# Start of the expert pipeline reordered: second token block's transpose and split moved earlier, and the first activation transposes folded into the next item's up-projection

A Trainium2 kernel in raw Bass, reviewed for correctness before it was run.

## The reference

~~~python
import math
import jax, jax.numpy as jnp
from jax import lax
import numpy as np
D_MODEL = 1024
BATCH = 1
SEQ = 512
DEPTH = 1
GRID_W = 64
CTX_LEN = 256
RET_HEADS = 4
RET_DK = D_MODEL // RET_HEADS
RET_DV = 2 * D_MODEL // RET_HEADS
RET_CHUNK = 128
DIFF_DH = 64
DIFF_HEADS = D_MODEL // (2 * DIFF_DH)
DIFF_DV = 2 * DIFF_DH
Q_BLOCK = 128
N_EXPERTS = 32
TOP_K = 4
D_FF = D_MODEL
SWIGLU_LIMIT = 7.0
SWIGLU_ALPHA = 1.702
MOE_BLOCK = 128
ROPE_BASE = 10000.0
EPS = 1e-6
RET_QK_W = RET_HEADS * RET_DK
RET_V_W = RET_HEADS * RET_DV
DIFF_QK_W = DIFF_HEADS * 2 * DIFF_DH
DIFF_V_W = DIFF_HEADS * DIFF_DV
IN_SPLITS = (RET_QK_W, RET_QK_W, RET_V_W, RET_V_W, DIFF_QK_W, DIFF_QK_W, DIFF_V_W, D_MODEL, D_MODEL)
IN_COLS = sum(IN_SPLITS)
kernel_name = "hybrid_retention_diffattn_moe_dit_block"
def _rmsnorm(x, g):
    xf = x.astype(jnp.float32)
    y = xf * lax.rsqrt(jnp.mean(xf * xf, axis=-1, keepdims=True) + EPS)
    return (y * g.astype(jnp.float32)).astype(x.dtype)
def _modulate(h, shift, scale):
    return h * (1.0 + scale) + shift
def _rope_axis(x, pos):
    half = x.shape[-1] // 2
    inv = ROPE_BASE ** (-jnp.arange(half, dtype=jnp.float32) / half)
    ang = pos.astype(jnp.float32)[:, None] * inv[None, :]
    cos, sin = jnp.cos(ang), jnp.sin(ang)
    x1 = x[..., :half].astype(jnp.float32)
    x2 = x[..., half:].astype(jnp.float32)
    return jnp.concatenate([x1 * cos - x2 * sin, x1 * sin + x2 * cos], axis=-1).astype(x.dtype)
def _rope_2d(x, row, col):
    d2 = x.shape[-1] // 2
    return jnp.concatenate([_rope_axis(x[..., :d2], row), _rope_axis(x[..., d2:], col)], axis=-1)
def _project(h, w_in):
    p = h @ w_in
    return jnp.split(p, np.cumsum(IN_SPLITS)[:-1].tolist(), axis=-1)
def _ret_heads(t, d):
    b, l, _ = t.shape
    return t.reshape(b, l, RET_HEADS, d).transpose(0, 2, 1, 3).astype(jnp.float32)
def _retention_scan(q, k, v, log_gamma, s0):
    b, h, l, _ = q.shape
    dv = v.shape[-1]
    n = l // RET_CHUNK
    def chunks(t):
        return t.reshape(b, h, n, RET_CHUNK, t.shape[-1]).transpose(2, 0, 1, 3, 4)
    j = jnp.arange(RET_CHUNK, dtype=jnp.float32)
    diff = j[:, None] - j[None, :]
    lg = log_gamma.astype(jnp.float32)
    decay_in = jnp.where(diff >= 0, jnp.exp(lg[:, None, None] * jnp.maximum(diff, 0.0)), 0.0)
    q_decay = jnp.exp(lg[:, None] * (j + 1.0))[:, :, None]
    k_decay = jnp.exp(lg[:, None] * (RET_CHUNK - 1.0 - j))[:, :, None]
    chunk_decay = jnp.exp(lg * RET_CHUNK)[:, None, None]
    def step(s, qkv):
        qc, kc, vc = qkv
        inner = jnp.einsum('bhid,bhjd->bhij', qc, kc) * decay_in
        o = jnp.einsum('bhij,bhjv->bhiv', inner, vc) + jnp.einsum('bhid,bhdv->bhiv', qc * q_decay, s)
        s = chunk_decay * s + jnp.einsum('bhjd,bhjv->bhdv', kc * k_decay, vc)
        return s, o
    s_fin, o = lax.scan(step, s0, (chunks(q), chunks(k), chunks(v)))
    return o.transpose(1, 2, 0, 3, 4).reshape(b, h, l, dv), s_fin
def _retention_bidir(q, k, v, log_g_fwd, log_g_bwd, s0_fwd, s0_bwd):
    o_f, s_f = _retention_scan(q, k, v, log_g_fwd, s0_fwd)
    flip = lambda t: t[:, :, ::-1]
    o_b, s_b = _retention_scan(flip(q), flip(k), flip(v), log_g_bwd, s0_bwd)
    return o_f + flip(o_b), s_f, s_b
def _diff_qk(t, g, row, col):
    b, l, _ = t.shape
    t = _rmsnorm(t.reshape(b, l, DIFF_HEADS, 2, DIFF_DH), g).transpose(0, 2, 3, 1, 4)
    if row is not None:
        t = _rope_2d(t, row, col)
    return t[:, :, 0], t[:, :, 1]
def _diff_attend(q1, q2, k1, k2, v, lam):
    scale = DIFF_DH ** -0.5
    s1 = jnp.einsum('bhqd,bhkd->bhqk', q1, k1).astype(jnp.float32) * scale
    s2 = jnp.einsum('bhqd,bhkd->bhqk', q2, k2).astype(jnp.float32) * scale
    a = jax.nn.softmax(s1, axis=-1) - lam * jax.nn.softmax(s2, axis=-1)
    return jnp.einsum('bhqk,bhkv->bhqv', a.astype(v.dtype), v)
def _diff_attend_blocks(q1, q2, k1, k2, v, lam):
    b, h, l, dh = q1.shape
    nb = l // Q_BLOCK
    blk = lambda t: t.reshape(b, h, nb, Q_BLOCK, dh).transpose(2, 0, 1, 3, 4)
    o = lax.map(lambda qq: _diff_attend(qq[0], qq[1], k1, k2, v, lam), (blk(q1), blk(q2)))
    return o.transpose(1, 2, 0, 3, 4).reshape(b, h, l, v.shape[-1])
def _moe(h, router_w, router_b, w1, b1, w2, b2):
    b, l, d = h.shape
    xt = h.reshape(-1, d)
    t = xt.shape[0]
    logits = (xt @ router_w + router_b).astype(jnp.float32)
    top_val, top_idx = lax.top_k(logits, TOP_K)
    gate = jax.nn.softmax(top_val, axis=-1)
    p = t * TOP_K
    expert_flat = top_idx.reshape(-1)
    order = jnp.argsort(expert_flat)
    sorted_e = expert_flat[order]
    counts = jnp.bincount(expert_flat, length=N_EXPERTS)
    padded = (counts + MOE_BLOCK - 1) // MOE_BLOCK * MOE_BLOCK
    pad_end = jnp.cumsum(padded)
    pad_start = pad_end - padded
    cnt_start = jnp.cumsum(counts) - counts
    dest = pad_start[sorted_e] + jnp.arange(p, dtype=jnp.int32) - cnt_start[sorted_e]
    n_blocks = -(-p // MOE_BLOCK) + N_EXPERTS
    rows = n_blocks * MOE_BLOCK
    row_tok = jnp.full((rows,), t, dtype=jnp.int32).at[dest].set((order // TOP_K).astype(jnp.int32))
    row_gate = jnp.zeros((rows,), jnp.float32).at[dest].set(gate.reshape(-1)[order])
    block_e = jnp.minimum(jnp.searchsorted(pad_end, jnp.arange(n_blocks) * MOE_BLOCK, side='right'),
                          N_EXPERTS - 1)
    x_pad = jnp.concatenate([xt, jnp.zeros((1, d), xt.dtype)], axis=0)
    xb = x_pad[row_tok].reshape(n_blocks, MOE_BLOCK, d)
    def expert_block(args):
        xblk, e = args
        hh = xblk @ w1[e] + b1[e]
        glu = jnp.minimum(hh[:, :D_FF], SWIGLU_LIMIT)
        lin = jnp.clip(hh[:, D_FF:], -SWIGLU_LIMIT, SWIGLU_LIMIT)
        act = glu * jax.nn.sigmoid(SWIGLU_ALPHA * glu) * (lin + 1.0)
        return act @ w2[e] + b2[e]
    yb = lax.map(expert_block, (xb, block_e)).reshape(rows, d)
    y = jax.ops.segment_sum(yb * row_gate[:, None].astype(yb.dtype), row_tok, num_segments=t + 1)[:t]
    return y.reshape(b, l, d)
def _layer(x, ctx, c, c_ctx, row, col, layer_idx, need_ctx_out,
           norm1_g, norm2_g, w_mod, b_mod, w_in, ret_decay_logit, ret_norm_g,
           diff_q_norm_g, diff_k_norm_g, diff_lambda, diff_norm_g,
           w_br_ret, w_br_diff, w_out, router_w, router_b, exp_w1, exp_b1, exp_w2, exp_b2):
    b, l, d = x.shape
    mod_l = (jax.nn.silu(c) @ w_mod + b_mod)[:, None, :]
    mod_c = (jax.nn.silu(c_ctx) @ w_mod + b_mod)[None, None, :]
    sh_a, sc_a, g_a, sh_f, sc_f, g_f = jnp.split(mod_l, 6, axis=-1)
    csh_a, csc_a, cg_a, csh_f, csc_f, cg_f = jnp.split(mod_c, 6, axis=-1)
    hl = _modulate(_rmsnorm(x, norm1_g), sh_a, sc_a)
    hc = _modulate(_rmsnorm(ctx, norm1_g), csh_a, csc_a)
    rq, rk, rv, rg, dq, dk, dv, ga, gb = _project(hl, w_in)
    crq, crk, crv, crg, cdq, cdk, cdv, cga, cgb = _project(hc, w_in)
    log_g = jax.nn.log_sigmoid(ret_decay_logit.astype(jnp.float32))
    qs = RET_DK ** -0.5
    lq = _rope_2d(_ret_heads(rq, RET_DK) * qs, row, col)
    lk = _rope_2d(_ret_heads(rk, RET_DK), row, col)
    lv = _ret_heads(rv, RET_DV)
    cq = _ret_heads(crq, RET_DK) * qs
    ck = _ret_heads(crk, RET_DK)
    cv = _ret_heads(crv, RET_DV)
    s0 = jnp.zeros((b, RET_HEADS, RET_DK, RET_DV), jnp.float32)
    ret_c, s_f, s_b = _retention_bidir(cq, ck, cv, log_g[0], log_g[1], s0, s0)
    ret_l, _, _ = _retention_bidir(lq, lk, lv, log_g[0], log_g[1], s_f, s_b)
    def ret_branch(o, gate):
        y = _rmsnorm(o, ret_norm_g[:, None, :])
        y = y.transpose(0, 2, 1, 3).reshape(o.shape[0], o.shape[2], RET_V_W).astype(gate.dtype)
        return (y * jax.nn.silu(gate)) @ w_br_ret
    lambda_init = 0.8 - 0.6 * math.exp(-0.3 * layer_idx)
    lp = diff_lambda.astype(jnp.float32)
    lam = jnp.exp(jnp.sum(lp[0] * lp[1])) - jnp.exp(jnp.sum(lp[2] * lp[3])) + lambda_init
    lq1, lq2 = _diff_qk(dq, diff_q_norm_g, row, col)
    lk1, lk2 = _diff_qk(dk, diff_k_norm_g, row, col)
    cq1, cq2 = _diff_qk(cdq, diff_q_norm_g, None, None)
    ck1, ck2 = _diff_qk(cdk, diff_k_norm_g, None, None)
    lvd = dv.reshape(b, l, DIFF_HEADS, DIFF_DV).transpose(0, 2, 1, 3)
    cvd = cdv.reshape(b, ctx.shape[1], DIFF_HEADS, DIFF_DV).transpose(0, 2, 1, 3)
    k1_all = jnp.concatenate([ck1, lk1], axis=2)
    k2_all = jnp.concatenate([ck2, lk2], axis=2)
    v_all = jnp.concatenate([cvd, lvd], axis=2)
    diff_l = _diff_attend_blocks(lq1, lq2, k1_all, k2_all, v_all, lam)
    def diff_branch(o):
        y = _rmsnorm(o, diff_norm_g) * (1.0 - lambda_init)
        y = y.transpose(0, 2, 1, 3).reshape(o.shape[0], o.shape[2], DIFF_V_W)
        return y @ w_br_diff
    def merge(yr, yd, gate_r, gate_d):
        return (jax.nn.sigmoid(gate_r) * yr + jax.nn.sigmoid(gate_d) * yd) @ w_out
    x_new = x + g_a * merge(ret_branch(ret_l, rg), diff_branch(diff_l), ga, gb)
    x_new = x_new + g_f * _moe(_modulate(_rmsnorm(x_new, norm2_g), sh_f, sc_f),
                               router_w, router_b, exp_w1, exp_b1, exp_w2, exp_b2)
    if need_ctx_out:
        diff_c = _diff_attend(cq1, cq2, ck1, ck2, cvd, lam)
        ctx = ctx + cg_a * merge(ret_branch(ret_c, crg), diff_branch(diff_c), cga, cgb)
        ctx = ctx + cg_f * _moe(_modulate(_rmsnorm(ctx, norm2_g), csh_f, csc_f),
                                router_w, router_b, exp_w1, exp_b1, exp_w2, exp_b2)
    return x_new, ctx
def setup_inputs(seed: int = 0) -> dict:
    key = jax.random.key(seed)
    ks = jax.random.split(key, 32)
    f32 = jnp.float32
    nrm = lambda k, shape, s: jax.random.normal(k, shape, f32) * s
    decay_base = jnp.asarray(np.log(2.0 ** (5 + np.arange(RET_HEADS)) - 1.0), f32)
    return {
        "x": nrm(ks[0], (BATCH, SEQ, D_MODEL), 1.0),
        "c": nrm(ks[1], (BATCH, D_MODEL), 1.0),
        "ctx": nrm(ks[2], (BATCH, CTX_LEN, D_MODEL), 1.0),
        "c_ctx": nrm(ks[3], (D_MODEL,), 1.0),
        "norm1_g": 1.0 + nrm(ks[4], (DEPTH, D_MODEL), 0.1),
        "norm2_g": 1.0 + nrm(ks[5], (DEPTH, D_MODEL), 0.1),
        "w_mod": nrm(ks[6], (DEPTH, D_MODEL, 6 * D_MODEL), 0.5 * D_MODEL ** -0.5),
        "b_mod": nrm(ks[7], (DEPTH, 6 * D_MODEL), 0.02),
        "w_in": nrm(ks[8], (DEPTH, D_MODEL, IN_COLS), D_MODEL ** -0.5),
        "ret_decay_logit": decay_base[None, None, :] + nrm(ks[9], (DEPTH, 2, RET_HEADS), 0.1),
        "ret_norm_g": 1.0 + nrm(ks[10], (DEPTH, RET_HEADS, RET_DV), 0.1),
        "diff_q_norm_g": 1.0 + nrm(ks[11], (DEPTH, DIFF_DH), 0.1),
        "diff_k_norm_g": 1.0 + nrm(ks[12], (DEPTH, DIFF_DH), 0.1),
        "diff_lambda": nrm(ks[13], (DEPTH, 4, DIFF_DH), 0.1),
        "diff_norm_g": 1.0 + nrm(ks[14], (DEPTH, DIFF_DV), 0.1),
        "w_br_ret": nrm(ks[15], (DEPTH, RET_V_W, D_MODEL), RET_V_W ** -0.5),
        "w_br_diff": nrm(ks[16], (DEPTH, DIFF_V_W, D_MODEL), DIFF_V_W ** -0.5),
        "w_out": nrm(ks[17], (DEPTH, D_MODEL, D_MODEL), D_MODEL ** -0.5),
        "router_w": nrm(ks[18], (DEPTH, D_MODEL, N_EXPERTS), D_MODEL ** -0.5),
        "router_b": nrm(ks[19], (DEPTH, N_EXPERTS), 0.01),
        "exp_w1": nrm(ks[20], (DEPTH, N_EXPERTS, D_MODEL, 2 * D_FF), D_MODEL ** -0.5),
        "exp_b1": nrm(ks[21], (DEPTH, N_EXPERTS, 2 * D_FF), 0.02),
        "exp_w2": nrm(ks[22], (DEPTH, N_EXPERTS, D_FF, D_MODEL), D_FF ** -0.5),
        "exp_b2": nrm(ks[23], (DEPTH, N_EXPERTS, D_MODEL), 0.02),
    }
def reference(x, c, ctx, c_ctx, norm1_g, norm2_g, w_mod, b_mod, w_in, ret_decay_logit, ret_norm_g,
              diff_q_norm_g, diff_k_norm_g, diff_lambda, diff_norm_g, w_br_ret, w_br_diff, w_out,
              router_w, router_b, exp_w1, exp_b1, exp_w2, exp_b2):
    n_tok = x.shape[1]
    ROWS = n_tok // GRID_W
    row = jnp.repeat(jnp.arange(ROWS, dtype=jnp.int32), GRID_W)
    col = jnp.tile(jnp.arange(GRID_W, dtype=jnp.int32), ROWS)
    for i in range(DEPTH):
        x, ctx = _layer(x, ctx, c, c_ctx, row, col, i, i < DEPTH - 1,
                        norm1_g[i], norm2_g[i], w_mod[i], b_mod[i], w_in[i], ret_decay_logit[i], ret_norm_g[i],
                        diff_q_norm_g[i], diff_k_norm_g[i], diff_lambda[i], diff_norm_g[i],
                        w_br_ret[i], w_br_diff[i], w_out[i], router_w[i], router_b[i],
                        exp_w1[i], exp_b1[i], exp_w2[i], exp_b2[i])
    return x
_drawn_inputs = setup_inputs
def setup_inputs(seed=0):
    import zlib
    import numpy as np
    out = dict(_drawn_inputs(seed))
    spreads = {}
    factors = {'ret_norm_g': 3.147,
     'diff_q_norm_g': 5.822,
     'diff_k_norm_g': 6.012,
     'diff_lambda': 8.0,
     'diff_norm_g': 2.776,
     'router_b': 4.099,
     'exp_b1': 8.0,
     'exp_b2': 8.0}
    for name, (base, spread) in spreads.items():
        noise = np.random.default_rng([zlib.crc32(name.encode()), seed]).standard_normal(out[name].shape)
        drawn = base * np.exp(spread * noise) if base else spread * noise
        out[name] = __import__('jax').numpy.asarray(drawn.astype(out[name].dtype))
    for name, factor in factors.items():
        out[name] = (out[name] * factor).astype(out[name].dtype)
    return out
~~~

## The kernel before

This version passed the check below.

Parts that the change does not touch are left out, as marked.

~~~python
import math
from contextlib import ExitStack
import concourse.bass as bass
from concourse import mybir
F32 = mybir.dt.float32
F32R = mybir.dt.float32r
BF16 = mybir.dt.bfloat16
I32 = mybir.dt.int32
U32 = mybir.dt.uint32
ALU = mybir.AluOpType
ACT = mybir.ActivationFunctionType
AX = mybir.AxisListType
P = 128
D = 1024
KC = D // P
L = 512
LT = L // P
C = 256
CT = C // P
T = L + C
TT = T // P
COL = 512
KH = 4
NRAW = 2
RSLOTS = 4
NSPL = 2
ERAW = 6
ESPL = 4
AHEAD = 3
RET_HEADS = 4
DK = D // RET_HEADS
DV = 2 * D // RET_HEADS
GRID_W = 64
GRID_H = L // GRID_W
DH = 64
HG = 4
GROUPS = 2
N_EXPERTS = 32
TOP_K = 4
LIMIT = 7.0
ALPHA = 1.702
GLU_TOP = ALPHA * LIMIT / (1.0 + math.exp(-ALPHA * LIMIT))
EPS = 1e-6
LAMBDA_INIT = 0.2
MAX_BLOCKS = L * TOP_K // P - 1 + N_EXPERTS
OVER = MAX_BLOCKS - N_EXPERTS
ITEMS = MAX_BLOCKS + 2
RQ, RK, RV, RG, DQ, DKK, DVV, GA, GB = 0, 1024, 2048, 4096, 6144, 7168, 8192, 9216, 10240
MOD_N = 8
MOD_SLOTS = 4
MOD_COLS = (0, 2, 1, 3)
RET0 = 0
RET = (RET0, 0, 0)
HEAD_N = 8
PIECES = 4
DIFF0 = RET0 + HEAD_N * RET_HEADS
DIFF = (DIFF0, 0, 0)
Q_AT, GA_AT, K_AT, GB_AT = (-2, 10), 2, (6, 14), 18
V_AT, FILL_AT, BR_AT, NEXT_AT = ((K_AT[0] + d, K_AT[1] + d) for d in (2, 4, 6, 8))
# ... lines 60 to 63 left out
FIRST = 8
C_ID = 0
C_TRI = C_ID + P
C_WIN = C_TRI + P
WIN = 2 * L - P
C_ROPE_R = C_WIN + WIN
C_ROPE_D = C_ROPE_R + 2 * GRID_H + 2 * GRID_W
C_IOTA = C_ROPE_D + LT * 2 * DH
C_TOK = C_IOTA + N_EXPERTS
C_THR = C_TOK + LT
C_CODE = C_THR + 1
C_EXP = C_CODE + 1
C_EYE3 = C_EXP + 1
N_CONST = C_EYE3 + N_EXPERTS
A_WORDS = 17920
A_XT, A_X, A_SQ, A_MOD, A_BMOD = 0, 6144, 12288, 13824, 15872
A_RAWQK = 0
A_QT, A_KT, A_V, A_GATE, A_DEC, A_TMP = 3072, 4096, 5632, 8704, 10752, 12288
A_ACC = A_WORDS - 4096
A_PROB = 0
A_AT = 3072
A_OY, A_DV, A_DQT, A_DKT = 4608, 5632, 8704, 10752
A_ACC2 = 0
A_XN = 4096
A_GFB, A_GAB, A_A2B, A_SH2B = 8192, 9216, 10240, 11264
A_H2T = 0
A_HT = 12288
A_BSRC = 2048
A_GAP = 13312
A_RT = 15872
A_EW = 10240
A_PICK, A_SLOTS = 14336, 15360
A_XG, A_Y, A_GS, A_TH, A_AC = 0, 1024, 2048, 3072, 9216
MOD_A = 2 * D // COL
V_BANKS = (5, 6, 7, 0, 1, 2)
G_BANKS = (3, 4, 5, 6)
QK_BANKS = (1, 2, 3, 4)
# ... lines 101 to 104 left out
Q_BANKS = ((1, 2, 3, 4), (5, 6, 0, 7))
K_BANKS = ((5, 6, 7, 0, 1, 2), (5, 6, 7, 0, 1, 2))
TURN_BANKS = ((3, 4), (3, 4))
GA_BANKS = (5, 6, 7, 0, 1, 2, 3, 4)
GB_BANKS = (5, 6, 0, 7, 4, 5, 6, 7)
V_SEQ = ((3, 4, 5, 0, 1, 2), (3, 4, 5, 0, 1, 2))
DONE_HEADS = 8 * RET_HEADS
DONE_Q, DONE_K, DONE_V = ((DONE_HEADS + a, DONE_HEADS + b) for a, b in ((0, 13), (3, 16), (8, 21)))
DONE_OUT = DONE_HEADS + 26
OUT_PART = ((0, 1), (0, 0), (1, 0), (1, 1))
OUT_RAW = (2, 0, 1, 3)
# ... lines 116 to 119 left out
TURN_CUTS = ((COL, T), (0, COL))
def at(i, per, k):
    return i * per + k
def chunk(i, j):
    return j if isinstance(i, int) and i == 0 else i * MOE_N - (MOE_N - FIRST) + j
def rounds(i, j):
    first = (j if isinstance(i, int) and i == 0 else j - (MOE_N - FIRST)) % ERAW
    before = (first < MOD_SLOTS) + (first + MOD_SLOTS < MOD_N) + (first in OUT_RAW[::3])
    if isinstance(i, int) and i == 0:
        return before + j // ERAW
    return i * (MOE_N // ERAW) + before + (j - (MOE_N - FIRST)) // ERAW
def act_bank(i, hf):
    return 6 + hf if isinstance(i, int) and i == 0 else hf
def raw_slot(i, j):
    return j % ERAW if isinstance(i, int) and i == 0 else (j - (MOE_N - FIRST)) % ERAW
class Steps:
    def __init__(self, eng, sem, base=0):
# ... lines 137 to 140 left out
    def wait(self):
        self.eng.wait_ge(self.sem, self.base + self.k)
def extra_blocks(eng, n_items, item):
    some = N_EXPERTS + 3
    with eng.Fori(N_EXPERTS, some) as i:
        with eng.If(i < n_items):
            item(i)
    with eng.If(some < n_items):
        with eng.Fori(some, MAX_BLOCKS) as i:
            with eng.If(i < n_items):
                item(i)
def build(nc, a, scratch):
    mod_d, h2_d, list_d, acc_d, accr_d = scratch
    ctx = ExitStack()
    with ctx:
        def sb(name, shape, dt=F32):
            return ctx.enter_context(nc.sbuf_tensor(name, shape, dt))
        def sem(name):
            return ctx.enter_context(nc.semaphore(name))
# ... lines 160 to 197 left out
        ps = ctx.enter_context(nc.psum_tensor("ps", [P, 8, 512], F32))
# ... lines 199 to 215 left out
        e_lo = sem("e_lo")
        e_used = sem("e_used")
        dve_pre = sem("dve_pre")
        pool_pre = sem("pool_pre")
# ... lines 220 to 320 left out
        pool_tick = sem("pool_tick")
        gathered = sem("gathered")
        xt_turned = sem("xt_turned")
        xt_hi = sem("xt_hi")
# ... lines 325 to 418 left out
        def _(sp):
            def load(src, base, per, i, j, cols=COL):
                m = base - RET0 + j - NRAW + 1
                if isinstance(i, int) and per * i + base - RET0 + j < NRAW:
                    if per * i + base - RET0 + j:
                        sp.wait_ge(mod_used, MOD_SLOTS + 1)
# ... lines 425 to 527 left out
            def one(e):
                return slice(e, e + 1) if isinstance(e, int) else bass.ds(e, 1)
            def load_w1(e, i, j):
                if isinstance(i, int) and i == 0 and j < RSLOTS:
                    sp.wait_ge(hi_made, OUT0 - RET0 + OUT_RAW.index(j) + 1)
                    sp.wait_ge(lo_made, OUT0 - RET0 + OUT_RAW.index(j) + 1)
                elif not isinstance(i, int) or j >= ERAW:
                    sp.wait_ge(e_lo, chunk(i, j) - ERAW + 1)
                sp.dma_start(e_raw[raw_slot(i, j)], a["exp_w1"][one(e), j * P:(j + 1) * P, :].rearrange(
                    "o p n -> p (o n)")).then_inc(e_loaded[raw_slot(i, j)], 16)
            def load_w2(e, i, j, k):
                sp.wait_ge(e_lo, chunk(i, j) - ERAW + 1)
                sp.dma_start(e_raw[raw_slot(i, j)].rearrange("p (a n) -> p a n", a=2),
                             a["exp_w2"][one(e), k * 2 * P:(k + 1) * 2 * P, :].rearrange(
# ... lines 542 to 551 left out
            sp.wait_ge(first_ready, 1)
            sp.wait_ge(gathered, 16)
            for j in range(RSLOTS - 1, ERAW):
                load_w1(0, 0, j)
            for t in range(LT):
                sp.dma_start(a["out"][t * P:(t + 1) * P, :], F(A_XN, LT, D)[:, t, :]).then_inc(stored, 16)
            for j in range(ERAW, FIRST):
                load_w1(0, 0, j)
            with sp.Fori(1, N_EXPERTS) as i:
                for j in range(FIRST):
                    load_w1(i, i, j)
                for k in range(MOE_N - FIRST):
                    load_w2(i - 1, i, FIRST + k, k)
            sp.wait_ge(items_ready, 1)
            n_items = sp.value_load(count_i[0:1, 0:1], min_val=N_EXPERTS, max_val=MAX_BLOCKS)
            def extra(i):
                e = sp.value_load(items_i[0:1, bass.ds(i + ITEMS, 1)], min_val=0, max_val=N_EXPERTS - 1)
                e0 = sp.value_load(items_i[0:1, bass.ds(i + ITEMS - 1, 1)], min_val=0, max_val=N_EXPERTS - 1)
                for j in range(FIRST):
                    load_w1(e, i, j)
                for k in range(MOE_N - FIRST):
                    load_w2(e0, i, FIRST + k, k)
            extra_blocks(sp, n_items, extra)
            end = sp.value_load(count_i[0:1, 1:2], min_val=N_EXPERTS - 1, max_val=MAX_BLOCKS - 1)
            e_end = sp.value_load(items_i[0:1, bass.ds(end + ITEMS, 1)], min_val=0, max_val=N_EXPERTS - 1)
            for k in range(MOE_N - FIRST):
                load_w2(e_end, end + 1, k, k)
            sp.wait_ge(last_added, 16)
            sp.wait_ge(stored, 16 * LT)
        @block.gpsimd
        def _(pool):
# ... lines 583 to 625 left out
            pool.dma_start(h2_d[L:L + P, :], F(A_ACC, D)).then_inc(s_init, 16)
            with pool.Fori(0, RET_HEADS) as h:
                pool.wait_ge(o_sq, at(h, LT, LT))
                rstd(ss[:, 0:LT], LT, DV, Steps(pool, pool_r, h)).then_inc(o_rstd, 1)
            PD = LT + TT + LT
            with pool.Fori(0, GROUPS) as g:
                for t in range(LT + TT):
                    sq = F(A_AT, 3, 512)[:, 2, :]
# ... lines 634 to 664 left out
            def gather(rows):
                pool.indirect_dma_start(F(A_XG, D), None, h2_d,
                                        bass.IndirectOffsetOnAxis(ap=rows, axis=0),
                                        bounds_check=L - 1, oob_is_err=False).then_inc(gathered, 16)
            firsti = first[:, :, :].bitcast(I32)
            for t in range(LT - 1):
# ... lines 671 to 681 left out
            pool.wait_ge(xt_turned, 2)
            pool.wait_ge(gathered, 16)
            gather(firsti[:, 1, 0:1])
            pool.wait_ge(listed, 16 * LT * TOP_K)
# ... lines 686 to 694 left out
            def next_gather(i, code2):
                pool.wait_ge(xt_turned, i * 2 + 4)
                pool.wait_ge(gathered, i * 16 + 32)
                hold()
                pool.tensor_copy(nxt[:, :], listsb[:, bass.ds(code2, 1), :].rearrange(
# ... lines 700 to 703 left out
            def scatter(i):
# ... lines 705 to 710 left out
                hold()
            def item(i):
                code = pool.value_load(items_i[0:1, bass.ds(i, 1)], min_val=0, max_val=4 * N_EXPERTS - 1)
                e1 = pool.value_load(items_i[0:1, bass.ds(i + ITEMS + 1, 1)], min_val=0, max_val=N_EXPERTS - 1)
# ... lines 715 to 729 left out
            pool.wait_ge(acc_init, 16 * LT)
            with pool.Fori(1, N_EXPERTS) as i:
                item(i)
            extra_blocks(pool, n_items, item)
            pool.wait_ge(gathered, n_items * 16 + 32)
            hold()
            pool.wait_ge(y_out, n_items + 1)
# ... lines 737 to 741 left out
        def _(act):
            def hi(base, per, i, j):
                s = j % NRAW
                if not (isinstance(i, int) and per * i + base + j - RET0 < NSPL):
                    act.wait_ge(w_used, at(i, per, base - RET0 + j - NSPL + 1))
                act.wait_ge(raw_loaded[s], at(i, 16 * per // NRAW, 16 * (base // NRAW + j // NRAW + 1)))
# ... lines 748 to 789 left out
            NQ, NU = LT + TT, LT * HG
# ... lines 791 to 1004 left out
            def hi_e(i, j):
                if isinstance(i, int) and i == 0 and j < ESPL:
                    act.wait_ge(tile_done, DONE_OUT + 2 * LT)
                else:
                    act.wait_ge(e_used, chunk(i, j) - ESPL + 1)
                s = raw_slot(i, j)
                act.wait_ge(e_loaded[s], rounds(i, j) * 16 + 16)
                act.activation(e_whi[j % ESPL], e_raw[s], ACT.Copy).then_inc(e_hi, 1)
            xthi = yhi[:, 0:2, :].rearrange("p a (k n) -> p (a k) n", n=P)
            acthi = ylo[:, 0:2, :].rearrange("p a (k n) -> p (a k) n", n=P)
            def x_high(n):
                for q in range(2):
                    act.wait_ge(xt_turned, n * 2 + q + 1)
                    act.activation(xthi[:, 4 * q:4 * q + 4, :], ps[:, q, :].rearrange("p (c n) -> p c n", c=4),
                                   ACT.Copy).then_inc(xt_hi, 1)
            def glu(i):
                act.wait_ge(e_used, chunk(i, FIRST - 1) + 1)
                act.activation(F(A_GS, D), psf[:, 2 * COL:4 * COL], ACT.Silu, scale=ALPHA).then_inc(glu_done, 1)
            def act_high(i):
                for hf in range(2):
                    act.wait_ge(act_turned, i * 2 + hf + 1)
                    act.activation(acthi[:, 4 * hf:4 * hf + 4, :], ps[:, act_bank(i, hf), :].rearrange("p (c n) -> p c n", c=4),
                                   ACT.Copy, scale=1.0 / ALPHA).then_inc(act_hi, 1)
            def item(i):
                for j in range(AHEAD, ESPL):
                    hi_e(i, j)
                if isinstance(i, int):
                    act.sem_inc(y_out, 1)
                act_high(i - 1)
                for j in range(ESPL, MOE_N - 1):
                    hi_e(i, j)
                glu(i)
                hi_e(i, MOE_N - 1)
                x_high(i + 1)
                for j in range(AHEAD):
                    hi_e(i + 1, j)
            row_squares(0)
            row_squares(1)
            x_columns(0, 0)
            x_columns(0, 1)
            gate_exp(0)
            x_columns(1, 0)
            x_columns(1, 1)
            row_squares(2)
            gate_exp(1)
            x_columns(2, 0)
            x_columns(2, 1)
            gate_exp(2)
            x_columns(3, 0)
            row_squares(3)
            x_columns(3, 1)
            gate_exp(3)
            hi_e(0, 0)
            hi_e(0, 1)
            act.wait_ge(b_loaded, 64)
            bsrc = F(A_BSRC, D)
            act.activation(bsrc[64:128, :], bsrc[64:128, :], ACT.Identity, bias=ones[64:128, 0:1]).then_inc(bias_hi, 1)
            act.wait_ge(bias_hi, 1)
            for q in range(2):
                act.activation(bias[q], bsrc[:, q * COL:(q + 1) * COL], ACT.Copy).then_inc(bias_hi, 1)
            hi_e(0, 2)
            hi_e(0, 3)
            x_high(0)
            act.wait_ge(b2_scaled, 1)
            act.activation(b23[0:32, :], b2, ACT.Copy).then_inc(gb_hi, 1)
            act.activation(b23[64:96, :], b2, ACT.Copy).then_inc(gb_hi, 1)
            act.wait_ge(route_step, 5)
            act.activation(dense3[0:32, :], ps[0:N_EXPERTS, 7, :], ACT.Copy).then_inc(gb_hi, 1)
            act.activation(dense3[32:64, :], ps[0:N_EXPERTS, 7, :], ACT.Copy).then_inc(gb_hi, 1)
            def bias_out(t):
                if t == 2:
                    act.wait_ge(stored, 16 * LT)
                act.wait_ge(gb_done, t + 1)
                if t == 0:
                    act.wait_ge(n2_sq, LT)
                for c in range(2):
                    act.activation(bias_rows[t][:, c * COL:(c + 1) * COL], ps[:, 6 + c, :],
                                   ACT.Copy).then_inc(gb_out, 1)
            for j in range(ESPL, FIRST - 1):
                hi_e(0, j)
            bias_out(0)
            hi_e(0, FIRST - 1)
            for t in range(1, LT):
                bias_out(t)
                if t < LT - 1:
                    hi_e(1, t - 1)
            act.activation(junk32[:, 0:1], ones[:, 0:1], ACT.Silu)
            glu(0)
            x_high(1)
            for j in range(LT - 2, AHEAD):
                hi_e(1, j)
            item(1)
            with act.Fori(2, N_EXPERTS) as i:
                item(i)
            act.wait_ge(items_ready, 1)
            n_items = act.value_load(count_i[0:1, 0:1], min_val=N_EXPERTS, max_val=MAX_BLOCKS)
            extra_blocks(act, n_items, item)
            end = act.value_load(count_i[0:1, 1:2], min_val=N_EXPERTS - 1, max_val=MAX_BLOCKS - 1)
            act_high(end)
            for j in range(AHEAD, ESPL):
                hi_e(end + 1, j)
        @block.vector
        def _(dve):
            V = nc.vector
            st = Steps(dve, dve_pre)
            def lo(base, per, i, j):
                s = j % NRAW
                dve.wait_ge(hi_made, at(i, per, base - RET0 + j + 1))
                dve.wait_ge(raw_loaded[s], at(i, 16 * per // NRAW, 16 * (base // NRAW + j // NRAW + 1)))
                V.tensor_tensor(wlo[:, j % NSPL, :, :], raw[:, s, :, :], whi[:, j % NSPL, :, :].bitcast(F32),
                                ALU.subtract).then_inc(lo_made, 1)
            def branch_ready(base, per, i, j, done, n, f):
                if f % 4 == 3:
                    dve.wait_ge(w_used, at(i, per, base - RET0 + j + f // 4 + 1))
                else:
                    dve.wait_ge(done, at(n, 6, f // 4 * 3 + f % 4 + 1))
            dve.wait_ge(c_tanh, 1)
            st.did(V.scalar_tensor_tensor(out=ct[:, :, :], in0=ct[:, :, :], scalar=1.0,
                                          in1=ps[:, 7, 0:2 * KC].rearrange("p (a k) -> p a k", a=2),
                                          op0=ALU.add, op1=ALU.mult))
            st.wait()
            V.tensor_scalar(ct[:, :, :], ct[:, :, :], 0.5, None, ALU.mult).then_inc(c_silu, 1)
            bm = F(A_BMOD, MOD_A, COL)
# ... lines 1128 to 1327 left out
            NQ, NU = LT + TT, LT * HG
# ... lines 1329 to 1608 left out
            def lo_e(i, j):
                s = raw_slot(i, j)
                dve.wait_ge(e_hi, chunk(i, j) + 1)
                dve.wait_ge(e_loaded[s], rounds(i, j) * 16 + 16)
                V.tensor_tensor(e_wlo[j % ESPL], e_raw[s], e_whi[j % ESPL].bitcast(F32),
# ... lines 1614 to 1689 left out
            actlo = ylo[:, 2:4, :].rearrange("p a (k n) -> p (a k) n", n=P)
            def x_low(n):
                for q in range(2):
                    dve.wait_ge(xt_hi, n * 2 + q + 1)
                    V.tensor_tensor(xtlo[:, 4 * q:4 * q + 4, :], ps[:, q, :].rearrange("p (c n) -> p c n", c=4),
                                    xthi[:, 4 * q:4 * q + 4, :].bitcast(F32), ALU.subtract).then_inc(xt_lo, 1)
            gs, ac = F(A_GS, D), F(A_AC, D)
            def activate(i, between):
                dve.wait_ge(e_used, chunk(i, FIRST - 1) + 1)
                V.tensor_scalar(ac, psf[:, 4 * COL:6 * COL], 1.0 - LIMIT, 1.0 + LIMIT, ALU.max,
                                ALU.min).then_inc(moe_step, 1)
                between()
                dve.wait_ge(glu_done, i + 1)
                dve.wait_ge(moe_step, i + 1)
# ... lines 1704 to 1713 left out
            def give_y(i, last):
                dve.wait_ge(cur_ready, i + 1)
                dve.wait_ge(e_used, last + 1)
                V.scalar_tensor_tensor(out=F(A_Y, D), in0=psf[:, 6 * COL:8 * COL], scalar=cur[:, 1:2].bitcast(F32),
                                       in1=F(A_GFB, D), op0=ALU.mult, op1=ALU.mult).then_inc(y_out, 1)
            def item(i):
                for j in range(AHEAD, ESPL):
                    lo_e(i, j)
                act_low(i - 1)
                if not isinstance(i, int):
                    give_y(i - 2, chunk(i - 1, MOE_N - 1))
                for j in range(ESPL, MOE_N - 1):
                    lo_e(i, j)
                activate(i, lambda: lo_e(i, MOE_N - 1))
                x_low(i + 1)
                for j in range(AHEAD):
                    lo_e(i + 1, j)
            x_low(0)
            for j in range(1, KH):
                lo_e(0, j)
            dve.wait_ge(ones_made, 5)
            dve.wait_ge(bias_hi, 3)
            for q in range(2):
                V.scalar_tensor_tensor(out=bias[q], in0=bias[q].bitcast(F32), scalar=low_rows[:, 0:1],
                                       in1=F(A_BSRC, D)[:, q * COL:(q + 1) * COL], op0=ALU.mult,
                                       op1=ALU.add).then_inc(bias_lo, 1)
            dve.wait_ge(gb_hi, 2)
            V.tensor_tensor(b23[32:64, :], b2, b23[0:32, :].bitcast(F32), ALU.subtract).then_inc(gb_lo, 1)
            dve.wait_ge(gb_hi, 4)
            V.tensor_tensor(dense3[64:96, :], ps[0:N_EXPERTS, 7, :], dense3[0:32, :].bitcast(F32),
                            ALU.subtract).then_inc(gb_lo, 1)
            for j in range(KH, FIRST):
                lo_e(0, j)
            for j in range(LT - 2):
                lo_e(1, j)
            activate(0, lambda: None)
            x_low(1)
            for j in range(LT - 2, AHEAD):
                lo_e(1, j)
            item(1)
            with dve.Fori(2, N_EXPERTS) as i:
                item(i)
            dve.wait_ge(items_ready, 1)
            n_items = dve.value_load(count_i[0:1, 0:1], min_val=N_EXPERTS, max_val=MAX_BLOCKS)
            extra_blocks(dve, n_items, item)
            end = dve.value_load(count_i[0:1, 1:2], min_val=N_EXPERTS - 1, max_val=MAX_BLOCKS - 1)
            act_low(end)
            give_y(end - 1, chunk(end, MOE_N - 1))
            for j in range(AHEAD, ESPL):
                lo_e(end + 1, j)
            give_y(end, chunk(end + 1, MOE_N - FIRST - 1))
        @block.tensor
        def _(pe):
            def mm(out, lhsT, rhs, start, stop, skip=False):
                return pe.matmul(out, lhsT, rhs, start=start, stop=stop, skip_group_check=skip)
            def split_ready(base, per, i, j):
                pe.wait_ge(lo_made, at(i, per, base - RET0 + j + 1))
            def proj_tokens(base, per, i, j0, tiles, bank, ready=None, half=None, xh=None, xl=None,
                            tile_done=None, between=None, seq=None, then=None):
                xh = xh or [hhi[:, k, :] for k in range(KC)]
                xl = xl or [hlo[:, k, :] for k in range(KC)]
                for kh in range(2):
                    j = j0 + kh
                    split_ready(base, per, i, j)
                    if half:
                        half(kh)
                    seq = seq or list(range(tiles))
                    order = [(kq, t) for kq in range(KH) for t in range(tiles)]
                    if tile_done and kh == 1:
                        order = [(kq, t) for t in seq for kq in range(KH)]
                    for kq, t in order:
# ... lines 1785 to 1793 left out
                        if tile_done and kk == KC - 1 and t != seq[-1]:
                            last.then_inc(tile_done, 1)
                            if then:
                                then(seq.index(t))
                        if between and t == tiles - 1 and kh == 0:
                            between(kk)
                    last.then_inc(w_used, 1)
            def branch(base, per, i, j0, done, ready, bank, free=None):
                for jj in range(2):
# ... lines 1803 to 1806 left out
                    for f, kq in order:
# ... lines 1808 to 1817 left out
                        if kq == KH - 1:
                            last.then_inc(done if f < 3 else w_used, 1)
            def gates(j0, bank, ready, between=None):
                for kh in range(2):
                    j = j0 + kh
# ... lines 1823 to 1825 left out
                    for kq, f in order:
# ... lines 1827 to 1835 left out
                        if kk == KC - 1:
                            last.then_inc(gate_done if f < 3 else w_used, 1)
                        if between and kh == 0 and f == 3:
                            between(kk)
                    if kh == 0:
                        last.then_inc(w_used, 1)
# ... lines 1842 to 1902 left out
            for h in range(RET_HEADS):
# ... lines 1904 to 1958 left out
                else:
                    proj_tokens(*DIFF, Q_AT[0], LT, lambda t: Q_BANKS[0][t], tile_done=tile_done, between=turn_between)
                def row_ready(kq):
                    pe.wait_ge(yt_lo, at(h, 4, 4))
# ... lines 1963 to 1968 left out
            NQ, NU = LT + TT, LT * HG
# ... lines 1970 to 1978 left out
            for g in range(GROUPS):
# ... lines 1980 to 2051 left out
                def turn_y(qt):
                    pe.wait_ge(yd_done, at(g, LT, qt + 1))
                    for c in range(HG):
                        last = pe.transpose(ps[:, 1 + c, qt * P:(qt + 1) * P],
                                            F(A_DQT, HG, L)[:, c, qt * P:(qt + 1) * P], ident)
                        if qt == LT - 1:
                            last.then_inc(yd_turned, 1)
                proj_tokens(*DIFF, K_AT[g], TT, lambda t: K_BANKS[g][t], k_ready, tile_done=tile_done, between=turn)
                proj_tokens(*DIFF, V_AT[g], TT, lambda t: K_BANKS[g][t], dv_ready, tile_done=tile_done,
                            between=turn_k, seq=V_SEQ[g], then=between_v)
                pe.wait_ge(dv_out, at(g, TT, TT))
                for u in range(NU):
# ... lines 2064 to 2081 left out
                if g == 0:
                    proj_tokens(*DIFF, Q_AT[1], LT, lambda t: Q_BANKS[1][t], q_ready_bank, tile_done=tile_done,
                                between=turn_last)
                else:
                    gates(GB_AT, GB_BANKS[0:4], last_head, turn_last)
# ... lines 2087 to 2181 left out
            turn_rows(3, 0)
            first_rows(0)
            out_part(3, 1, 1)
            first_rows(1)
            logits(3, 0)
            places(2)
            turn_rows(3, 1)
            logits(3, 1)
            first_rows(2)
            places(3)
            first_rows(3)
            pe.wait_ge(m_ready, 2 * LT)
            for t in range(LT):
                last = mm(ps[0:96, 3, 0:1], mask3[:, t, :], ones[:, 0:1], t == 0, t == LT - 1)
            last.then_inc(route_step, 1)
            pe.wait_ge(flag_ready, 1)
            mm(ps[0:96, 3, 0:1], tri[0:96, 0:96], small[0:96, 0:1], True, True).then_inc(route_step, 1)
            pe.wait_ge(flag_ready, 2)
            oh = small[0:96, 8:8 + OVER + 2]
            mm(ps[0:1, 3, 0:OVER + 2], cst[0:96, C_CODE:C_CODE + 1], oh, True, True)
            mm(ps[0:1, 3, OVER + 2:2 * OVER + 4], cst[0:96, C_EXP:C_EXP + 1], oh, True, True)
            mm(ps[0:1, 3, 2 * OVER + 4:2 * OVER + 5], small[0:96, 0:1], ones[0:96, 0:1], True, True).then_inc(route_step, 1)
            xthi = yhi[:, 0:2, :].rearrange("p a (k n) -> p (a k) n", n=P)
            xtlo = yhi[:, 2:4, :].rearrange("p a (k n) -> p (a k) n", n=P)
            acthi = ylo[:, 0:2, :].rearrange("p a (k n) -> p (a k) n", n=P)
            actlo = ylo[:, 2:4, :].rearrange("p a (k n) -> p (a k) n", n=P)
            def turn_x():
                for q in range(2):
                    for c in range(4):
                        k = 4 * q + c
                        last = pe.transpose(ps[:, q, c * P:(c + 1) * P], F(A_XG, D)[:, k * P:(k + 1) * P], ident)
                    last.then_inc(xt_turned, 1)
            def turn_act(i):
                pe.wait_ge(act_done, i + 1)
                if isinstance(i, int):
                    pe.wait_ge(gb_out, 2 * LT)
                for hf in range(2):
                    if not isinstance(i, int):
                        pe.wait_ge(xt_lo, i * 2 + 3 + hf)
                    for c in range(4):
                        last = pe.transpose(ps[:, act_bank(i, hf), c * P:(c + 1) * P],
                                            F(A_AC, 2, COL)[:, hf, c * P:(c + 1) * P], ident)
                    last.then_inc(act_turned, 1)
            def up(i, between=None):
                pe.wait_ge(sel_ready, i + 1)
                pe.wait_ge(e_lo, chunk(i, 0) + 1)
                late = isinstance(i, int)
                def add_bias():
                    for b in (0, 2, 1, 3):
                        r = slice(b // 2 * 64, b // 2 * 64 + 64)
                        last = mm(ps[:, 2 + b, :], sel[r, :], bias[b % 2][r], not late, False)
                    last.then_inc(sel_used, 1)
                if not late:
                    add_bias()
                for kk in range(KC):
                    if kk:
                        pe.wait_ge(e_lo, chunk(i, kk) + 1)
                    if late and kk == KH:
                        pe.wait_ge(xt_lo, 2)
                        pe.wait_ge(bias_lo, 2)
                        add_bias()
                    for b in range(4):
                        o = ps[:, 2 + b, :]
                        cols = slice(b * COL, (b + 1) * COL)
                        wh, wl = e_whi[kk % ESPL][:, cols], e_wlo[kk % ESPL][:, cols]
                        mm(o, xthi[:, kk, :], wh, late and kk == 0, False)
                        mm(o, xthi[:, kk, :], wl, False, False)
                        last = mm(o, xtlo[:, kk, :], wh, False, kk == KC - 1)
                    last.then_inc(e_used, 1)
                    if between:
                        between(kk)
            def down(i, at_i, j0):
                pe.wait_ge(act_lo, i * 2 + 2)
                pe.wait_ge(y_out, i + 1)
                for k in range(MOE_N - FIRST):
                    j = j0 + k
                    pe.wait_ge(e_lo, chunk(at_i, j) + 1)
                    for q in range(2):
                        kk = 2 * k + q
                        for c in range(2):
                            o = ps[:, 6 + c, :]
                            cols = slice(q * D + c * COL, q * D + (c + 1) * COL)
                            wh, wl = e_whi[j % ESPL][:, cols], e_wlo[j % ESPL][:, cols]
                            mm(o, acthi[:, kk, :], wh, kk == 0, False)
                            mm(o, acthi[:, kk, :], wl, False, False)
                            last = mm(o, actlo[:, kk, :], wh, False, kk == KC - 1)
                    last.then_inc(e_used, 1)
            def item(i):
                up(i)
                pe.wait_ge(gathered, i * 16 + 32)
                pe.wait_ge(act_lo, i * 2)
                turn_x()
                down(i - 1, i, FIRST)
                turn_act(i)
            pe.wait_ge(route_ready, LT)
            pe.wait_ge(dense_ready, LT)
            for t in range(LT):
                last = pe.transpose(ps[0:N_EXPERTS, 7, t * P:(t + 1) * P], dense[:, t, 2:2 + N_EXPERTS], ident)
            last.then_inc(route_step, 1)
            pe.wait_ge(first_ready, 1)
            pe.wait_ge(items_ready, 1)
            pe.wait_ge(gathered, 16)
            turn_x()
            pe.wait_ge(xt_lo, 1)
            def bias_part(kk):
                t = kk - 3
                if not 0 <= t < LT:
                    return
                if t:
                    pe.wait_ge(gb_out, 2 * t)
                else:
                    pe.wait_ge(gb_lo, 2)
                for c in range(2):
                    last = mm(ps[:, 6 + c, :], dense3[:, t * P:(t + 1) * P], b23[:, c * COL:(c + 1) * COL], True, True)
                last.then_inc(gb_done, 1)
            up(0, bias_part)
            pe.wait_ge(gathered, 32)
            turn_x()
            turn_act(0)
            pe.wait_ge(xt_lo, 4)
            with pe.Fori(1, N_EXPERTS) as i:
                item(i)
            n_items = pe.value_load(count_i[0:1, 0:1], min_val=N_EXPERTS, max_val=MAX_BLOCKS)
            extra_blocks(pe, n_items, item)
            end = pe.value_load(count_i[0:1, 1:2], min_val=N_EXPERTS - 1, max_val=MAX_BLOCKS - 1)
            down(end, end + 1, 0)
_INS = {
    "x": (L, D), "c": (1, D), "ctx": (C, D), "c_ctx": (D,), "norm1_g": (1, D), "norm2_g": (1, D),
    "w_mod": (D, 6 * D), "b_mod": (1, 6 * D), "w_in": (D, 11 * D), "ret_decay_logit": (1, 8),
    "ret_norm_g": (RET_HEADS, DV), "diff_q_norm_g": (1, DH), "diff_k_norm_g": (1, DH),
    "diff_lambda": (1, 4 * DH), "diff_norm_g": (1, 2 * DH), "w_br_ret": (2 * D, D), "w_br_diff": (D, D),
    "w_out": (D, D), "router_w": (D, N_EXPERTS), "router_b": (1, N_EXPERTS),
    "exp_w1": (N_EXPERTS, D, 2 * D), "exp_b1": (N_EXPERTS, 2 * D),
    "exp_w2": (N_EXPERTS, D, D), "exp_b2": (N_EXPERTS, D),
}
def constants(np):
    c = np.zeros((P, N_CONST), np.float32)
    p = np.arange(P)
    c[:, C_ID:C_ID + P] = np.eye(P)
    c[:, C_TRI:C_TRI + P] = p[:, None] < p[None, :]
    c[:, C_WIN:C_WIN + WIN] = np.arange(WIN)[None, :] - (L - P) - p[:, None]
    def angles(half, pos):
        inv = np.float32(10000.0) ** (-np.arange(half, dtype=np.float32) / np.float32(half))
        return pos.astype(np.float32)[None, :] * inv.astype(np.float32)[:, None]
    sign = np.where(p < 64, 1.0, -1.0)[:, None]
    o = C_ROPE_R
    for n in (GRID_H, GRID_W):
        ang = angles(DK // 4, np.arange(n))[p % (DK // 4)].astype(np.float64)
        c[:, o:o + n] = np.cos(ang)
        c[:, o + n:o + 2 * n] = sign * np.sin(ang)
        o += 2 * n
    for t in range(LT):
        tok = t * P + p
        tab = np.zeros((P, 2, 2, 2, 16))
        for ax, pos in enumerate((tok // GRID_W, tok % GRID_W)):
# ... lines 2337 to 2348 left out
def kernel(**inputs):
    import numpy as np
    import concourse.bacc as bacc
    from concourse.bass_utils import run_bass_kernel_spmd
    nc = bacc.Bacc("TRN2", target_bir_lowering=False, num_devices=1)
    arrays, aps = {}, {}
    for name, shape in _INS.items():
        arrays[f"in_{name}"] = np.ascontiguousarray(np.asarray(inputs[name]).reshape(shape))
        aps[name] = nc.dram_tensor(f"in_{name}", shape, F32, kind="ExternalInput").ap()
    arrays["in_consts"] = constants(np)
    aps["consts"] = nc.dram_tensor("in_consts", (P, N_CONST), F32, kind="ExternalInput").ap()
    aps["out"] = nc.dram_tensor("out_x", (L, D), F32, kind="ExternalOutput").ap()
    scratch = (
        nc.dram_tensor("mod_rows_d", (2, 6 * D), F32, kind="Internal").ap(),
        nc.dram_tensor("h2_d", (L + P, D), F32, kind="Internal").ap(),
        nc.dram_tensor("list_d", (L * N_EXPERTS, 2), I32, kind="Internal").ap(),
        nc.dram_tensor("acc_d", (L + P, D), F32, kind="Internal").ap(),
        nc.dram_tensor("accr_d", (P, 4096), F32, kind="Internal").ap(),
# ... lines 2367 to 2371 left out
~~~

## The change

The change shortens the hand-over from item 0 to item 1 of the expert loop. The second gathered block is transposed inside `up(0)` at `kk == FIRST - 2`, and the Scalar and Vector engines split it before they run the SwiGLU of item 0. Item 1 is peeled from the tensor engine's loop, so its up-projection can start at once, and the transposes of item 0's activation follow its first weight chunk. Item 0's own split is also issued one chunk conversion earlier.

~~~diff
--- before.py
+++ after.py
@@ -1062,10 +1062,10 @@
             act.wait_ge(bias_hi, 1)
             for q in range(2):
                 act.activation(bias[q], bsrc[:, q * COL:(q + 1) * COL], ACT.Copy).then_inc(bias_hi, 1)
             hi_e(0, 2)
+            x_high(0)
             hi_e(0, 3)
-            x_high(0)
             act.wait_ge(b2_scaled, 1)
             act.activation(b23[0:32, :], b2, ACT.Copy).then_inc(gb_hi, 1)
             act.activation(b23[64:96, :], b2, ACT.Copy).then_inc(gb_hi, 1)
             act.wait_ge(route_step, 5)
@@ -1088,10 +1088,11 @@
                 bias_out(t)
                 if t < LT - 1:
                     hi_e(1, t - 1)
             act.activation(junk32[:, 0:1], ones[:, 0:1], ACT.Silu)
+            act.wait_ge(e_used, chunk(0, FIRST - 1) + 1)
+            x_high(1)
             glu(0)
-            x_high(1)
             for j in range(LT - 2, AHEAD):
                 hi_e(1, j)
             item(1)
             with act.Fori(2, N_EXPERTS) as i:
@@ -1745,10 +1746,10 @@
             for j in range(KH, FIRST):
                 lo_e(0, j)
             for j in range(LT - 2):
                 lo_e(1, j)
+            x_low(1)
             activate(0, lambda: None)
-            x_low(1)
             for j in range(LT - 2, AHEAD):
                 lo_e(1, j)
             item(1)
             with dve.Fori(2, N_EXPERTS) as i:
@@ -2212,21 +2213,22 @@
                         last = pe.transpose(ps[:, q, c * P:(c + 1) * P], F(A_XG, D)[:, k * P:(k + 1) * P], ident)
                     last.then_inc(xt_turned, 1)
             def turn_act(i):
                 pe.wait_ge(act_done, i + 1)
-                if isinstance(i, int):
+                early = isinstance(i, int) and i == 0
+                if early:
                     pe.wait_ge(gb_out, 2 * LT)
                 for hf in range(2):
-                    if not isinstance(i, int):
+                    if not early:
                         pe.wait_ge(xt_lo, i * 2 + 3 + hf)
                     for c in range(4):
                         last = pe.transpose(ps[:, act_bank(i, hf), c * P:(c + 1) * P],
                                             F(A_AC, 2, COL)[:, hf, c * P:(c + 1) * P], ident)
                     last.then_inc(act_turned, 1)
             def up(i, between=None):
                 pe.wait_ge(sel_ready, i + 1)
                 pe.wait_ge(e_lo, chunk(i, 0) + 1)
-                late = isinstance(i, int)
+                late = isinstance(i, int) and i == 0
                 def add_bias():
                     for b in (0, 2, 1, 3):
                         r = slice(b // 2 * 64, b // 2 * 64 + 64)
                         last = mm(ps[:, 2 + b, :], sel[r, :], bias[b % 2][r], not late, False)
@@ -2265,10 +2267,10 @@
                             mm(o, acthi[:, kk, :], wh, kk == 0, False)
                             mm(o, acthi[:, kk, :], wl, False, False)
                             last = mm(o, actlo[:, kk, :], wh, False, kk == KC - 1)
                     last.then_inc(e_used, 1)
-            def item(i):
-                up(i)
+            def item(i, between=None):
+                up(i, between)
                 pe.wait_ge(gathered, i * 16 + 32)
                 pe.wait_ge(act_lo, i * 2)
                 turn_x()
                 down(i - 1, i, FIRST)
@@ -2283,8 +2285,11 @@
             pe.wait_ge(gathered, 16)
             turn_x()
             pe.wait_ge(xt_lo, 1)
             def bias_part(kk):
+                if kk == FIRST - 2:
+                    pe.wait_ge(gathered, 32)
+                    turn_x()
                 t = kk - 3
                 if not 0 <= t < LT:
                     return
                 if t:
@@ -2294,13 +2299,14 @@
                 for c in range(2):
                     last = mm(ps[:, 6 + c, :], dense3[:, t * P:(t + 1) * P], b23[:, c * COL:(c + 1) * COL], True, True)
                 last.then_inc(gb_done, 1)
             up(0, bias_part)
-            pe.wait_ge(gathered, 32)
-            turn_x()
-            turn_act(0)
             pe.wait_ge(xt_lo, 4)
-            with pe.Fori(1, N_EXPERTS) as i:
+            def first_act(kk):
+                if kk == 0:
+                    turn_act(0)
+            item(1, first_act)
+            with pe.Fori(2, N_EXPERTS) as i:
                 item(i)
             n_items = pe.value_load(count_i[0:1, 0:1], min_val=N_EXPERTS, max_val=MAX_BLOCKS)
             extra_blocks(pe, n_items, item)
             end = pe.value_load(count_i[0:1, 1:2], min_val=N_EXPERTS - 1, max_val=MAX_BLOCKS - 1)
~~~

## The check

The check is the build for the chip, then a run in the instruction-level simulator with its race detector on. The run must end, and the outputs must be finite and agree with the reference within bounds. The ways it can end:

A. it passes
B. a data race: two accesses to the same memory (SBUF, PSUM or DRAM) that nothing orders, a PSUM bank conflict among them
C. a semaphore race: a wait that different increments can meet, or an increment or clear that is not ordered with a wait and can change what the wait sees
D. deadlock or hang: instructions wait on each other for ever, whether the build finds the cycle, the simulator stops, or the run times out
E. NaN or inf turns up in an output or on the way
F. wrong values: finite, but they differ from the reference by more than the check allows
G. a read of memory that was never written or still holds another tile's data, or an access out of bounds
H. the build refuses the kernel: no space, an operand or instruction that the hardware rules do not allow, or a check of the builder such as low-precision accumulation
I. the chip stops the program with an error

## The review, before the run

The counts use `MOE_N` = 12, from four `exp_w2` loads after `FIRST` = 8. `chunk(0,j)` is then j and `chunk(1,j)` is 8+j.

**PSUM banks 2 to 5 (least trusted).** `up(i)` always writes `ps[:, 2 + b, :]`, with no double buffer. `glu(i)` reads `psf[:, 2*COL:4*COL]` (banks 2 and 3). `activate(i)` reads `psf[:, 4*COL:6*COL]` (banks 4 and 5).

Before the change, the release was `turn_act(0)`, which ran before item 1 and opens with `pe.wait_ge(act_done, i + 1)`. That wait comes after both reads. Now `turn_act(0)` is called by `first_act` at `kk == 0`, after `add_bias()` and after the twelve matmuls of chunk 0. The waits left ahead of the first write of `up(1)` are these:
- `pe.wait_ge(xt_lo, 4)`: met by `x_low(1)`, which now precedes `activate(0)` on Vector. It needs only `x_high(1)`, which now precedes `glu(0)` on Scalar.
- `sel_ready` 2: the visible code suggests the pool engine builds the selector, since its item loads `e1`. Its producer is not shown, but nothing shown ties it to the activation.
- `e_lo` 9: met by `lo_e(1, 0)`, issued before `x_low(1)`.

None of these follows `glu(0)` or the clamp of `activate(0)`. `late` is now false for i = 1, so `add_bias()` goes first with start=True, on banks 2, 4, 3, 5. Real timing overlaps too. Scalar enters `glu(0)` while Vector finishes `x_low(1)`. At `xt_lo` 4 the tensor engine starts on bank 2, and Vector starts its clamp on banks 4 and 5. The Trainium skill's PSUM page says that a TensorE write and another engine's read of one bank and quadrant at once collide, and that the hardware does not stall them. In later items `turn_act(i-1)` comes before `up(i)`, so only the peeled item is exposed.

**Banks 0 and 1.** The second `turn_x` runs at kk = 6. `up(0)` waits `xt_lo` 2 at kk = 4, so both readers of the first transposes are done. Item 1's `turn_x` follows `xt_lo` 4. Safe.

**Banks 6 and 7.** `turn_act(0)` still waits `gb_out` 8. `down(0, 1, FIRST)` waits `act_lo` 2, after both splits have read them. Safe.

**`xthi` and `xtlo`.** `x_high(1)` would overwrite operands of `up(0)`, but the new `act.wait_ge(e_used, chunk(0, FIRST - 1) + 1)` is 8, all of `up(0)`. `x_low(1)` inherits this through `xt_hi` 3 and 4. Safe.

**`A_XG`.** Transposes 3 and 4 wait `gathered` 32. The third gather waits `xt_turned` 4. Safe.

**Deadlock.** The second gather needs `xt_turned` 2 and `gathered` 16, both available before kk = 6. `bias_out(3)` needs `gb_done` 4, given at kk = 6. Scalar's `e_used` 8 needs `e_lo` 8, from `hi_e(0, 7)` after `bias_out(0)`. `act_done` 1 needs `glu_done` 1 and no later PE step. `hi_e(1, 4)` needs `e_used` 9, from chunk 0 of `up(1)`. No cycle.

**Peeled item.** `down(0, 1, 8)` takes `chunk(1, 8..11)` = 16 to 19. `turn_act(1)` uses `act_bank(1, hf)` = hf and waits `xt_lo` 5 and 6. The loop from 2 continues with the same counts. Semaphore totals are unchanged.

**`A_AC` and `A_GS`.** `turn_act(0)` reads `A_AC` after `act_done` 1. `glu(1)` and `activate(1)` wait `e_used` 16, behind that transpose in PE order. Safe.

**Earlier `x_high(0)`.** It depends on `xt_turned` 1 and 2, not on chunk 3. `hi_e(0, 3)` only moves later. Safe.

**Build and numerics.** Shapes, dtypes and arithmetic are unchanged. The transposes inside `up(0)` use banks apart from the open groups. Had no detector been on, the overwrite would also corrupt item 0's hidden values.

Chances: A 5%, B 87%, C 2%, D 2%, E 0.5%, F 2%, G 0.5%, H 0.5%, I 0.5%.

Forecast: B

## The result

The version failed with a data race.

~~~text
PsumBankConflict: PSUM bank conflict (core 0): PE WRITE(ps) and the earlier Activation READ(ps) both use PSUM bank 2, partitions 0-31, and nothing orders them: the earlier instruction is Activation instruction #498 and engine PE is only synchronized with Activation instructions through #497. Two engines may not access one 2048-byte PSUM bank within the same 32-partition quadrant at the same time, reads included and whether or not their bytes overlap (here partitions 0-127 on Activation and 0-127 on PE): the bank is one single-ported RAM per partition and the hardware does not arbitrate. On trn2 the NEFF runs to completion and NRT reports TRAINIUM_NC_ERROR_TYPE_PSUM_COLLISION (NRT_EXEC_COMPLETED_WITH_ERR, code 1004), a colliding read can return corrupted data and a colliding Activation or DVE write is mostly dropped; measured for every pairing of a PE write, an Activation read or write and a DVE read or write in one block, clean across quadrants and across banks. Order the two with a semaphore wait, or put them on different banks. (neuron-cc's scheduler fences such pairs, in a pass concourse does not run; Tile serializes the accesses to each PSUM bank.)
Prior Instruction I-2541 : ACT Activation wait:S[e_used]>=8 out=[dt.float32@ar_set+2048:[[17920, 128], [1, 1024]]] in=[dt.float32@ps_set+1024:[[4096, 128], [1, 1024]], 0, 1.702, 0] func=ActivationFunctionType.Silu  update:S[glu_done]++1
Current Instruction I-10646 :  PE Matmult wait:S[e_lo]>=9 out=[dt.float32@ps_set+1024:[[4096, 128], [1, 512]]] in=[dt.float32r@hhi_set+4096:[[6144, 64], [1, 512]], dt.float32r@hhi_set+5120:[[6144, 64], [1, 128]]] start_tensor_calc=True stop_tensor_calc=False tile_size=(64, 128) tile_position=(0, 0) 
~~~

## The repair

A later version passed the same check. Against the failing version:

~~~diff
--- before.py
+++ after.py
@@ -1083,21 +1083,20 @@
             for j in range(ESPL, FIRST - 1):
                 hi_e(0, j)
             bias_out(0)
             hi_e(0, FIRST - 1)
             for t in range(1, LT):
                 bias_out(t)
                 if t < LT - 1:
                     hi_e(1, t - 1)
             act.activation(junk32[:, 0:1], ones[:, 0:1], ACT.Silu)
-            act.wait_ge(e_used, chunk(0, FIRST - 1) + 1)
+            glu(0)
             x_high(1)
-            glu(0)
             for j in range(LT - 2, AHEAD):
                 hi_e(1, j)
             item(1)
             with act.Fori(2, N_EXPERTS) as i:
                 item(i)
             act.wait_ge(items_ready, 1)
             n_items = act.value_load(count_i[0:1, 0:1], min_val=N_EXPERTS, max_val=MAX_BLOCKS)
             extra_blocks(act, n_items, item)
             end = act.value_load(count_i[0:1, 1:2], min_val=N_EXPERTS - 1, max_val=MAX_BLOCKS - 1)
@@ -1741,20 +1740,19 @@
             dve.wait_ge(gb_hi, 2)
             V.tensor_tensor(b23[32:64, :], b2, b23[0:32, :].bitcast(F32), ALU.subtract).then_inc(gb_lo, 1)
             dve.wait_ge(gb_hi, 4)
             V.tensor_tensor(dense3[64:96, :], ps[0:N_EXPERTS, 7, :], dense3[0:32, :].bitcast(F32),
                             ALU.subtract).then_inc(gb_lo, 1)
             for j in range(KH, FIRST):
                 lo_e(0, j)
             for j in range(LT - 2):
                 lo_e(1, j)
-            x_low(1)
-            activate(0, lambda: None)
+            activate(0, lambda: x_low(1))
             for j in range(LT - 2, AHEAD):
                 lo_e(1, j)
             item(1)
             with dve.Fori(2, N_EXPERTS) as i:
                 item(i)
             dve.wait_ge(items_ready, 1)
             n_items = dve.value_load(count_i[0:1, 0:1], min_val=N_EXPERTS, max_val=MAX_BLOCKS)
             extra_blocks(dve, n_items, item)
             end = dve.value_load(count_i[0:1, 1:2], min_val=N_EXPERTS - 1, max_val=MAX_BLOCKS - 1)
@@ -2294,18 +2292,20 @@
                     return
                 if t:
                     pe.wait_ge(gb_out, 2 * t)
                 else:
                     pe.wait_ge(gb_lo, 2)
                 for c in range(2):
                     last = mm(ps[:, 6 + c, :], dense3[:, t * P:(t + 1) * P], b23[:, c * COL:(c + 1) * COL], True, True)
                 last.then_inc(gb_done, 1)
             up(0, bias_part)
+            pe.wait_ge(glu_done, 1)
+            pe.wait_ge(moe_step, 1)
             pe.wait_ge(xt_lo, 4)
             def first_act(kk):
                 if kk == 0:
                     turn_act(0)
             item(1, first_act)
             with pe.Fori(2, N_EXPERTS) as i:
                 item(i)
             n_items = pe.value_load(count_i[0:1, 0:1], min_val=N_EXPERTS, max_val=MAX_BLOCKS)
             extra_blocks(pe, n_items, item)
~~~

## Which parts matter

Each of these was run through the same check:

- only the part of the repair at lines 1750 to 1751 (from `x_low(1)`) of the failing version: failed with a data race, as before
- only the part of the repair at lines 2303 to 2303 (from `pe.wait_ge(xt_lo, 4)`) of the failing version: passed the check

## Why

The fault is a lost release of PSUM banks 2 to 5 between item 0 and item 1. `up(i)` always writes `ps[:, 2 + b, :]`, so both items use the same four banks. Item 0's results there are read by two engines. Scalar's `glu(0)` reads `psf[:, 2 * COL:4 * COL]`, banks 2 and 3. Vector's clamp in `activate(0)` reads `psf[:, 4 * COL:6 * COL]`, banks 4 and 5.

In the passing version `turn_act(0)` stood between `up(0)` and item 1. Its first line, `pe.wait_ge(act_done, i + 1)`, held the tensor engine until item 0's activation was finished, which is after both reads. The change calls `turn_act(0)` from `first_act` when `kk == 0`. Inside `up(1)` that point comes after `add_bias()` and after the matmuls of chunk 0. The wait still exists, but it now follows the writes it used to guard.

The other ordering was removed as well. Scalar runs `x_high(1)` before `glu(0)`, and Vector runs `x_low(1)` before `activate(0)`. So `pe.wait_ge(xt_lo, 4)` proves that the splits are done and says nothing about the two reads of item 0.

The message agrees with this. The matmul waits `S[e_lo]>=9`, which is `chunk(1, 0) + 1`. It writes `ps_set+1024`, bank 2, with `start_tensor_calc=True` from 64 rows. That is the first matmul of `add_bias()` in `up(1)`, which is issued first because `late` is false for i = 1, as it was when item 1 ran in the loop. The earlier access is a Silu with scale 1.702, a wait on `e_used` of 8 and an increment of `glu_done`, so it is `glu(0)`. The tensor engine is synchronised through Activation #497 and the Silu is #498. That fits an `xt_lo` chain that ends at the last instruction of `x_high(1)`.

The runs of parts decide what cures it. The part at line 2303 passed alone: `pe.wait_ge(glu_done, 1)` and `pe.wait_ge(moe_step, 1)` before `xt_lo` 4. `glu_done` is raised by the Silu itself and `moe_step` by the clamp itself. Each reader therefore finishes before any write of `up(1)`, so this is a real cure and does not merely silence the check.

The part at lines 1750 to 1751, `activate(0, lambda: x_low(1))`, failed alone. It puts the clamp before `x_low(1)` on Vector but leaves `glu(0)` behind `x_high(1)` on Scalar, so bank 2 stays unordered.

The Scalar hunk, `glu(0)` before `x_high(1)`, is not needed either, since line 2303 passed without it. Its deleted `e_used` wait is not lost, because `glu(0)` holds the same one. By the code, the two reorderings together would put both reads before `xt_lo` 4 without the new waits; not run.

The evidence leaves some points open. The two new waits were not run apart. The tool stopped at bank 2, so the same conflict on banks 3 to 5 is read from the code. The message of the failing part run is not printed. No run shows the cost in time of the new waits.

## On a chip

Yes: the Trainium skill's PSUM page says that a TensorE write and a ScalarE read of one bank and quadrant at once are not arbitrated, raise a collision error (status 1004) and can return wrong data to the reader. By the code, `up(1)` could also overwrite item 0's results before `glu(0)` has read them; that the two overlap in time on a chip is likely from the code, but not run.

## The review in hindsight

The review was right on the letter, the engine pair and the bank. The deciding step was to list every wait left ahead of the first write of `up(1)` and ask what each proves: "None of these follows `glu(0)` or the clamp of `activate(0)`." It also saw that `late` is false for i = 1, which puts `add_bias()` first, in the order of banks 2, 4, 3, 5; its "now" is loose, since item 1 had that order in the loop of the passing version too. Bank 2 is the one the tool named.

It handled the left-out producer of `sel_ready` fairly, saying that it is not shown; the tool's "only synchronized with Activation instructions through #497" later confirmed that this wait does not order the read.

One small flaw is that "Real timing overlaps too" and "the overwrite would also corrupt item 0's hidden values" were put as facts without durations. The race needs neither, since the missing order is enough.

## What to carry to other kernels

When a call that begins with a wait is moved later, list what that wait guarded, including buffers the call itself never touches. Here `turn_act(0)` transposes into banks 6 and 7, yet its `act_done` wait was what released banks 2 to 5. When work is reordered on a producer engine, check again what each downstream semaphore value still proves. Before a PSUM bank is written again, check for each instruction that read it, on every engine, which of the writer's waits proves that this read has finished.
